# A change to a kernel

A Trainium2 kernel in raw Bass. Each change is traced through the code before it is run; then its result is given, and at the end why.

## The inputs

From the reference program:

~~~python
D_MODEL = 1024
BATCH = 1
SEQ = 256
DEPTH = 2
N_MIXERS = 2
N_MLA_LAYERS = (DEPTH + 1) // 2
N_SB_LAYERS = DEPTH // 2
BLOCK_Q = 128
EPS = 1e-6
MLA_HEADS = 8
MLA_Q_LORA = 384
MLA_KV_LORA = 256
MLA_NOPE = 128
MLA_ROPE = 64
MLA_V = 128
ROPE_THETA = 10000.0
POS_OFFSET_MAX = 4096
SB_HEADS = 8
SB_HEAD_DIM = D_MODEL // SB_HEADS
MEM_LEN = 256
MEM_HEADS = 4
MEM_HEAD_DIM = 128
D_FF = 4 * D_MODEL
NEG_BIG = -1e30
N_A_LAYERS = DEPTH // 2
N_B_LAYERS = DEPTH - N_A_LAYERS
ALPHA = (2.0 * DEPTH) ** 0.25
BETA = (8.0 * DEPTH) ** -0.25
LN_EPS = 1e-5
NEG_INF = -1e30
RET_HEADS = 4
RET_QK_DIM = D_MODEL // RET_HEADS
RET_V_DIM = 2 * D_MODEL // RET_HEADS
RET_CHUNK = 128
RET_IN = 2 * RET_HEADS * RET_QK_DIM + 2 * RET_HEADS * RET_V_DIM
NSA_HEADS = 16
NSA_GROUPS = 4
NSA_REP = NSA_HEADS // NSA_GROUPS
NSA_HEAD_DIM = D_MODEL // NSA_HEADS
N_BRANCH = 3
CMP_STRIDE = 16
CMP_LEN = 2 * CMP_STRIDE
CMP_HIDDEN = 256
SLC_BLOCK = 64
SLC_TOPK = 16
WINDOW = 512
Q_BLOCK = 128
def setup_inputs(seed=0):
    out = dict(first_inputs(seed))
    for name, value in second_inputs(seed + 1).items():
        if name != "x":
            out[name + "_2"] = value
    return out
def setup_inputs(seed=0):
    import zlib
    import numpy as np
    out = dict(_drawn_inputs(seed))
    spreads = {}
    factors = {'norm_mix': 3.725,
     'norm_cross': 8.0,
     'norm_mem': 7.554,
     'mla_g_q': 8.0,
     'mla_g_kv': 5.909,
     'ada_b_2': 3.32,
     'kv_ada_b_2': 29.213,
     'cmp_pe_2': 8.0,
     'cmp_b1_2': 62.566}
    for name, (base, spread) in spreads.items():
        noise = np.random.default_rng([zlib.crc32(name.encode()), seed]).standard_normal(out[name].shape)
        drawn = base * np.exp(spread * noise) if base else spread * noise
        out[name] = jnp.asarray(drawn.astype(out[name].dtype))
    for name, factor in factors.items():
        out[name] = (out[name] * factor).astype(out[name].dtype)
    return out
~~~

## The kernel

This version passes the check below. Parts that the changes do not touch are left out, as marked.

~~~python
import concourse.bass as bass
import numpy as np
from concourse import mybir
from contextlib import ExitStack
F32 = mybir.dt.float32
F32R = mybir.dt.float32r
I32 = mybir.dt.int32
U32 = mybir.dt.uint32
ALU = mybir.AluOpType
ACT = mybir.ActivationFunctionType
AX_X = mybir.AxisListType.X
P = 128
D = 1024
C = D // P
T = 256
TB = T // P
# ... lines 17 to 19 left out
DEPTH = 2
# ... lines 21 to 24 left out
NSA_H, NSA_G, NSA_D = 16, 4, 64
# ... lines 26 to 51 left out
MODS = DEPTH * 48 + 16
# ... lines 53 to 62 left out
def shape_constants():
# ... lines 64 to 66 left out
    iota = np.broadcast_to(np.arange(P, dtype=f), (P, P))
# ... lines 68 to 78 left out
    keep = np.concatenate([eye, iota, np.ones((P, P), f), np.zeros((P, P), f), causal,
# ... lines 80 to 90 left out
    first = np.concatenate([strict, rot, twice, rot_twice], axis=1)
# ... lines 92 to 101 left out
    return {"keep_const": np.ascontiguousarray(keep), "first_const": np.ascontiguousarray(first),
            "ret_const": np.ascontiguousarray(ret)}
class Count:
    def __init__(self):
        self.n = 0
    def up(self, k=1):
        self.n += k
        return self.n
def build(nc, I, out):
    with ExitStack() as ctx:
        def sb(name, shape, dt=F32):
            return ctx.enter_context(nc.sbuf_tensor(name, shape, dt))
        def sem(name):
            return ctx.enter_context(nc.semaphore(name))
        hT = sb("hT", [P, C, T])
        with ExitStack() as first_life:
            ring = first_life.enter_context(nc.sbuf_tensor("ring", [P, RING, PANEL], F32))
            xn = first_life.enter_context(nc.sbuf_tensor("xn", [P, C, T], F32))
            hot_rows = first_life.enter_context(nc.sbuf_tensor("hot_rows", [P, C, T], F32))
        tile_ring = sb("tile_ring", [P, RING, D])
        w_high = sb("w_high", [P, 2, D], F32R)
        w_low = sb("w_low", [P, 2, D], F32R)
        x_high = sb("x_high", [P, C, T], F32R)
        x_low = sb("x_low", [P, C, T], F32R)
        keep = sb("keep", [P, I["keep_const"].shape[1]])
# ... lines 127 to 133 stand in the diff
        route = sb("route", [P, TB, 3, P])
        spare = sb("spare", [P, 4 * T])
        slots = spare[:, 0:3 * T].rearrange("p (k t) -> p k t", t=T)
        spread = sb("spread", [P, 4 * T])
        whole = (spread, spare)
        std, rstd = spread[:, 0:2 * T], spread[:, 2 * T:4 * T]
        small = sb("small", [P, 64])
        arena = sb("arena", [P, P * T])
        mod_sums = nc.dram_tensor("mod_sums", (MODS // 2, P, 256), F32, kind="Internal").ap()
        ps = ctx.enter_context(nc.psum_tensor("ps", [P, 8, 512], F32))
# ... lines 144 to 148 left out
        ident, iota, ones, zeros = const(P), const(P), const(P), const(P)
# ... lines 150 to 155 left out
        V_LNG, V_LNB, V_KVB, V_C, V_B1 = P, P + 32, P + 64, P + 80, P + 88
        V_ADAB = 2 * P
        M_KV = 96
# ... lines 159 to 181 left out
        oT = mem(16, T)
        sq = mem(16, T)
# ... lines 184 to 186 left out
        first = mem(TB * T + 3 * P)
        strict, rot, twice, rot_twice = first[:, 0:512], first[:, 512:640], first[:, 640:768], first[:, 768:896]
# ... lines 189 to 191 left out
        lat = mem(6, T)
        relu = lat[:, 0:4, :].rearrange("p (a b) t -> p a (b t)", b=2)
# ... lines 194 to 200 left out
        mod_row = arena[0:1, 0:MODS * P]
        mod_rows = vec_rows[0:MODS, 0, :]
        whole_x = sq[:, 0:C, :]
        pos_i = sq.rearrange("p a b -> p (a b)")[:, 0:T].bitcast(I32)
        x_rows = oT.rearrange("p a b -> p (a b)").rearrange("p (s f) -> p s f", s=4)
# ... lines 206 to 236 left out
        hot_col = xn[:, :, :].rearrange("p a b -> p (a b)").rearrange("p (b t n) -> p b t n", b=2, n=P)
# ... lines 238 to 245 left out
        operand_ready = sem("operand_ready")
        dve_step = sem("dve_step")
        act_step = sem("act_step")
        stats_done = sem("stats_done")
# ... lines 250 to 255 stand in the diff
        pool_step = sem("pool_step")
        ret_loaded = sem("ret_loaded")
        c_ready = sem("c_ready")
        trig_asked = sem("trig_asked")
# ... lines 260 to 283 left out
        gate_stored = sem("gate_stored")
        routed = sem("routed")
        pick_exp = sem("pick_exp")
        row_hot = sem("row_hot")
# ... lines 288 to 293 stand in the diff
        def bank(u):
            return ps[:, u % BANKS, :]
        def bank2(u, n=T):
            return ps[:, u % BANKS, 0:2 * n].rearrange("p (a t) -> p a t", t=n)
        block = ctx.enter_context(nc.Block())
        @block.sync
        def _(sp):
            units = Count()
            bare = Count()
            issued = Count()
            freed = [None] * RING
            def panels(count, issue, free):
# ... lines 306 to 327 left out
            def columns(w, count, width=256, chunks=C):
                v = w.rearrange("(c p) n -> p c n", p=P)
                def issue(i, s):
                    sp.dma_start(ring[:, s, 0:chunks * width].rearrange("p (c n) -> p c n", n=width),
                                 v[:, :, bass.ds(i * width, width)]).then_inc(loaded[s], 16)
                panels(count, issue, by_unit())
                units.up(count)
            split, tile_freed = Count(), [None] * RING
# ... lines 336 to 372 left out
            sp.dma_start(first[:, :], I["first_const"]).then_inc(const_loaded, 16)
# ... lines 374 to 416 left out
            def cross_and_mlp(l):
# ... lines 418 to 420 left out
                if l == 1:
                    for a in range(2):
                        sp.wait_ge(mod_stored[a], 16 * MODS // 4)
# ... lines 424 to 514 left out
        def _(pool):
# ... lines 516 to 518 left out
            def modulation(w, count):
# ... lines 520 to 522 left out
                def pair(j, begun=True, ahead=True):
# ... lines 524 to 552 left out
            for l in range(DEPTH):
                n0 = TURNED_TILES[l]
                with pool.Fori(0, P // 2) as j:
                    for a in range(2):
                        pool.wait_ge(high_ready, j * 2 + (n0 + a + 1))
                        nc.gpsimd.tensor_tensor(w_low[:, a, :], whole[a][:, :], w_high[:, a, :].bitcast(F32),
                                                ALU.subtract).then_inc(low_ready, 1)
# ... lines 560 to 562 left out
                with pool.Fori(0, T // 16) as j:
                    for b in range(2):
                        pool.wait_ge(unit_done, j * 4 + (u0 + 2 * b - 2))
                        cols = slots[:, 1, bass.ds(j * 16 + b * 8, 8)].unsqueeze(2).broadcast_to([P, 8, P])
                        nc.gpsimd.tensor_tensor(hot_col[:, b, :, :], wide, cols, ALU.subtract).then_inc(col_diff, 1)
        @block.tensor
        def _(pe):
            units, operands, loads = Count(), Count(), [0] * RING
            panels = Count()
            items, outs, hidden = Count(), Count(), Count()
            split = Count()
            def slot_ready(dmas=1):
                s = panels.n % RING
                panels.up()
# ... lines 577 to 587 left out
            def wait_operand():
                pe.wait_ge(operand_ready, operands.up())
            def stream(count, body):
                if count >= 2 * RING and count % RING == 0:
                    s0, u0 = panels.n, units.n
# ... lines 593 to 600 left out
                    panels.up(count)
# ... lines 602 to 607 left out
            def feature_major(src, chunks=C):
                def body(s, u):
                    w = ring[:, s, 0:chunks * 256].rearrange("p (c n) -> p c n", n=256)
                    for f in range(2):
                        for c in range(chunks):
                            mm = nc.tensor.matmul(ps[:, u % BANKS, f * T:(f + 1) * T], w[:, c, f * P:(f + 1) * P],
                                                  src[:, c, :], start=c == 0, stop=c == chunks - 1)
                    return mm
                return body
            def token_major(src, n=256):
                def body(s, u):
                    w = ring[:, s, 0:C * n].rearrange("p (c n) -> p c n", n=n)
                    for b in range(TB):
                        for c in range(C):
                            mm = nc.tensor.matmul(ps[:, u % BANKS, b * n:(b + 1) * n], src[:, c, b * P:(b + 1) * P],
                                                  w[:, c, :], start=c == 0, stop=c == C - 1)
# ... lines 624 to 632 stand in the diff
            def sum_over(src, chunks):
                for c in chunks:
                    mm = nc.tensor.matmul(ps[:, 7, 0:T], ones, src[:, c, :], start=c == chunks[0], stop=c == chunks[-1])
                mm.then_inc(mean_done, 1)
            def out_rows(count, src, dmas=1):
                open_sums(src)
                def body(s, first):
                    w = ring[:, s, :].rearrange("p (c n) -> p c n", n=D)
                    for c in range(2):
                        for f in range(C):
                            mm = nc.tensor.matmul(ps[:, 4 + f // 2, (f % 2) * T:(f % 2 + 1) * T],
                                                  w[:, c, f * P:(f + 1) * P], src[:, first + c, :],
                                                  start=False, stop=True, skip_group_check=True)
                    return mm
                if count >= 2 * RING:
                    s0 = panels.n
# ... lines 649 to 655 left out
                    panels.up(count)
# ... lines 657 to 659 left out
            def products(dst, w_cols, a, x_chunk, first, last, **kw):
                nc.tensor.matmul(dst, w_high[:, a, w_cols], x_high[:, x_chunk, :], start=first, stop=last and bool(kw), **kw)
                nc.tensor.matmul(dst, w_high[:, a, w_cols], x_low[:, x_chunk, :], start=False, stop=last and bool(kw), **kw)
                return nc.tensor.matmul(dst, w_low[:, a, w_cols], x_high[:, x_chunk, :], start=False, stop=last, **kw)
            def split_columns(count):
                n0, u0 = split.n, units.n
                with pe.Fori(0, count // BANKS) as j:
                    for k in range(2 * BANKS):
# ... lines 668 to 671 left out
                        for c in range(C):
                            mm = products(ps[:, (u0 + q) % BANKS, a * T:(a + 1) * T], slice(c * P, (c + 1) * P), a, c,
# ... lines 674 to 677 left out
            def split_rows(src, count):
                open_sums(src)
                n0 = split.n
                with pe.Fori(0, count // RING) as j:
                    for k in range(RING):
                        pe.wait_ge(low_ready, j * RING + (n0 + k + 1))
                        for f in range(C):
                            mm = products(ps[:, 4 + f // 2, (f % 2) * T:(f % 2 + 1) * T], slice(f * P, (f + 1) * P),
# ... lines 686 to 804 left out
            def mla_scores(h, dst):
                half = slice(ROPE * (h % 2), ROPE * (h % 2) + ROPE)
                for b in range(TB):
                    blk_q = slice(b * P, (b + 1) * P)
# ... lines 809 to 814 left out
            out_rows(4, oT)
            def modulations():
                for _ in range(MODS // 16):
                    s = slot_ready()
                    for a in range(4):
                        u = open_unit()
                        nc.tensor.matmul(ps[0:1, u % BANKS, :], ones[:, 0:1], ring[:, s, a * 512:(a + 1) * 512],
# ... lines 822 to 824 left out
                nc.tensor.transpose(bank(u)[:, 0:MODS], mod_rows, ident[0:MODS, 0:MODS]).then_inc(unit_done, 1)
            def cross_and_mlp(l):
                squares([range(C)])
                squares([range(C)])
                wait_operand()
                stream(2, feature_major(xn))
# ... lines 831 to 844 left out
                out_rows(2, oT)
                if l == 1:
                    modulations()
                squares([range(C)])
# ... lines 849 to 853 left out
            squares([range(C)])
            wait_operand()
            stream(4, token_major(whole_x))
# ... lines 857 to 861 left out
                    mm = nc.tensor.matmul(dst[:, b * T:(b + 1) * T], QT[:, h, b * P:(b + 1) * P], KT[:, h, :],
                                          start=True, stop=True)
                return mm
            attend(SB_H, 1, sb_scores, turn_causal, weigh_causal(lambda h, kb: VT[:, kb, h * HD:(h + 1) * HD]))
# ... lines 866 to 875 stand in the diff
                pe.wait_ge(keys_loaded, 32 * (l + 1))
                for i in range(4):
                    u = open_unit()
# ... lines 879 to 903 left out
                def multiply(k, j, begun):
# ... lines 905 to 908 left out
                    for c in range(C):
                        mm = products(ps[:, 4 + a, 0:T], slice(c * P, (c + 1) * P), a, c, c == 0, c == C - 1)
# ... lines 911 to 946 left out
            stream(8, token_major(whole_x))
# ... lines 948 to 969 left out
            for h in range(RET_H):
                if h:
                    wait_operand()
                sum_over(oT, range(4 * h, 4 * h + 4))
            for h in range(RET_H):
                squares([range(4 * h, 4 * h + 4)])
            wait_operand()
            split_rows(oT, 2 * C)
# ... lines 978 to 984 stand in the diff
                for pair in range(2):
                    u = open_unit()
                    for e in range(2):
                        col = (2 * pair + e) * NSA_D
                        for k in range(C):
                            mm = nc.tensor.matmul(ps[0:NSA_D, u % BANKS, e * T:(e + 1) * T], w[:, k, col:col + NSA_D],
                                                  xn[:, k, :], start=k == 0, stop=k == C - 1)
                    mm.then_inc(unit_done, 1)
            for body in (feature_major(xn), token_major(xn), feature_major(xn), token_major(xn)):
# ... lines 994 to 1020 left out
            for i in range(4):
# ... lines 1022 to 1024 left out
                for r in range(2):
                    for c in range(C):
                        mm = nc.tensor.matmul(ps[:, u % BANKS, r * T:(r + 1) * T], w[:, c, r, :], xn[:, c, :],
                                              start=c == 0, stop=c == C - 1)
                mm.then_inc(unit_done, 1)
            stream(1, token_major(xn, 48))
            all_taken()
            def nsa_item(i):
                pair, e, kind = i // 6, (i // 3) % 2, i % 3
                group = 2 * (pair // 4) + e
                return pair, e, kind, group, slice(e * NSA_D, (e + 1) * NSA_D)
            def nsa_scores(i, dst):
                pair, e, kind, g, half = nsa_item(i)
                for b in range(TB):
# ... lines 1039 to 1044 left out
                    mm = nc.tensor.matmul(o, QT[half, pair, b * P:(b + 1) * P], keys, start=True, stop=True)
# ... lines 1046 to 1052 left out
            def nsa_weigh(i, pT, dst):
                pair, e, kind, g, half = nsa_item(i)
# ... lines 1055 to 1058 left out
                cols = slice(g * NSA_D, (g + 1) * NSA_D)
# ... lines 1060 to 1076 left out
        def _(act):
            stats, items, steps, relus = Count(), Count(), Count(), Count()
            split, pairs, row_highs, opens = Count(), Count(), Count(), Count()
            A = nc.scalar.activation
            def deviation(widths, eps):
                act.wait_ge(stats_done, stats.up())
# ... lines 1083 to 1095 left out
            def cross_and_mlp(l, u0, rows0):
# ... lines 1097 to 1104 left out
                def relu_of(q, j, begun):
# ... lines 1106 to 1108 left out
                    A(relu[:, q % 2, :], ps[:, (u0 + q) % BANKS, :], ACT.Relu).then_inc(unit_taken, 1)
# ... lines 1110 to 1113 left out
            def high_columns(count, u0, tail=None):
                n0, p0 = split.n, pairs.n
                def high(k, j, begun=True):
# ... lines 1117 to 1122 left out
                    A(w_high[:, k % 2, :], tile_ring[:, k % RING, :], ACT.Copy).then_inc(high_ready, 1)
                def body(j, begun=True, ahead=True):
                    for q in range(BANKS):
                        for k in (2 * q + 2, 2 * q + 3):
                            if k < 2 * BANKS or ahead:
                                high(k, j, begun)
                        if tail:
                            tail(q, j, begun)
                high(0, 0, False)
                high(1, 0, False)
# ... lines 1133 to 1140 left out
            def high_rows(src, count, rows0):
                n0, r0 = split.n, row_highs.n
                act.wait_ge(sums_open, opens.up())
                def chunk(k, j):
                    A(x_high[:, k % RING, :], src[:, j * RING + k, :], ACT.Copy).then_inc(row_high, 1)
                def body(j, begun=True, ahead=True):
                    for k in range(RING):
# ... lines 1148 to 1150 left out
                        A(w_high[:, k % 2, :], tile_ring[:, k, :], ACT.Copy).then_inc(high_ready, 1)
# ... lines 1152 to 1163 left out
            A(c_act[:, :], vecs[:, V_C:V_C + C], ACT.Silu).then_inc(c_ready, 1)
            act.wait_ge(trig_asked, 1)
            A(cosT, trig[:, 0, :], ACT.Sin)
            A(sinT, trig[:, 1, :], ACT.Sin).then_inc(trig_ready, 1)
# ... lines 1168 to 1173 left out
            act.wait_ge(unit_done, UNITS["sb"] + 4)
            high_columns(8, UNITS["sb"] + 4)
            for i in range(SB_H + 1):
                if i < SB_H:
                    a = items.n + i
                    act.wait_ge(exp_asked, a + 1)
                    A(fail[:, a % 2, :], fail[:, a % 2, :], ACT.Exp).then_inc(act_step, 1)
                    act.wait_ge(act_step, steps.up())
                    A(fail[:, a % 2, :], fail[:, a % 2, :], ACT.Ln, bias=1.0).then_inc(exp_done, 1)
                if i >= 1:
                    a = items.n + i - 1
                    act.wait_ge(tail_ready, i)
                    A(prob[:, a % 3, :], prob[:, a % 3, :], ACT.Exp).then_inc(probs_ready, 1)
            items.up(SB_H)
# ... lines 1188 to 1195 stand in the diff
                BODY = 2 * RING
                n_it = P // BODY
                def turned_tile(k):
                    b = TURN_BANKS[k % BODY % 3]
                    return ps[:, b:b + 2, :].rearrange("p a b -> p (a b)")
                def copy(k, j, begun=True):
# ... lines 1202 to 1204 left out
                    A(whole[k % 2][:, :], turned_tile(k), ACT.Copy)
                def high(k, j, begun=True):
                    if begun or k >= 2:
                        act.wait_ge(act_sums, j * BODY + (t0 + k - 1))
                    A(w_high[:, k % 2, :], turned_tile(k), ACT.Copy).then_inc(high_ready, 1)
                def gelu(k, j):
                    act.wait_ge(act_sums, j * BODY + (t0 + k + 1))
                    A(gates[:, j * BODY + k, :], ps[:, 4 + k % 2, 0:T], ACT.Gelu_apprx_tanh).then_inc(gate_stored, 1)
                def tiles(j, ahead=True):
                    for k in range(BODY):
                        if k + 2 < BODY or ahead:
                            high(k + 2, j)
# ... lines 1217 to 1219 left out
                for k in range(2):
                    copy(k, 0, begun=l > 0)
                    high(k, 0, begun=l > 0)
# ... lines 1223 to 1230 left out
                A(route[:, :, 2, :], route[:, :, 2, :], ACT.Exp).then_inc(pick_exp, 1)
                s0 = steps.n
                with act.Fori(0, T // 16) as j:
                    for b in range(2):
                        act.wait_ge(col_diff, j * 2 + (l * T // 8 + b + 1))
                        A(hot_col[:, b, :, :], hot_col[:, b, :, :], ACT.Abs).then_inc(act_step, 1)
                        act.wait_ge(act_step, j * 2 + (s0 + b + 1))
                        A(hot_col[:, b, :, :], hot_col[:, b, :, :], ACT.Relu, bias=1.0, scale=-1.0).then_inc(col_hot, 1)
# ... lines 1239 to 1241 left out
            act.wait_ge(unit_done, UNITS["retention"] + 8)
            high_columns(16, UNITS["retention"] + 8)
            act.wait_ge(unit_taken, UNITS["groups"])
            A(gT, gT, ACT.Silu).then_inc(silu_ready, 1)
# ... lines 1246 to 1254 stand in the diff
                    ins = A(cmp_hid[:, c, f, :], ps[:, 4 + 2 * c + f, 0:NSA_G * N_CMP], ACT.Gelu_apprx_tanh,
                            bias=vecs[:, V_B1 + 2 * c + f:V_B1 + 2 * c + f + 1])
            ins.then_inc(cmp_ready, 1)
            act.wait_ge(unit_taken, UNITS["route1"])
# ... lines 1259 to 1265 stand in the diff
        def _(v):
            units, steps, means, items, outs = (Count() for _ in range(5))
            operands, hidden, silus, picks = (Count() for _ in range(4))
            stds, bare = Count(), Count()
            split, row_highs = Count(), Count()
            V = nc.vector
            def settle(k=1):
                v.wait_ge(dve_step, steps.up(k))
# ... lines 1274 to 1289 left out
            def low_columns(count, op, done=unit_done, taken=unit_taken, looped=True):
                n0, u0 = split.n, units.n
                def low(k, j):
                    v.wait_ge(high_ready, j * (2 * BANKS) + (n0 + k + 1))
                    V.tensor_tensor(w_low[:, k % 2, :], tile_ring[:, k % RING, :], w_high[:, k % 2, :].bitcast(F32),
                                    ALU.subtract).then_inc(low_ready, 1)
# ... lines 1296 to 1314 left out
            def low_rows(src, count):
                n0, r0 = split.n, row_highs.n
                def chunk(k, j):
                    v.wait_ge(row_high, j * RING + (r0 + k + 1))
                    V.tensor_tensor(x_low[:, k % RING, :], src[:, j * RING + k, :], x_high[:, k % RING, :].bitcast(F32),
                                    ALU.subtract)
                def body(j, ahead=True):
                    for k in range(RING):
                        v.wait_ge(high_ready, j * RING + (n0 + k + 1))
                        V.tensor_tensor(w_low[:, k % 2, :], tile_ring[:, k, :], w_high[:, k % 2, :].bitcast(F32),
                                        ALU.subtract).then_inc(low_ready, 1)
# ... lines 1326 to 1333 left out
            def parts():
                V.tensor_copy(x_high[:, :, :], whole_x).then_inc(dve_step, 1)
                settle()
                operand(V.tensor_tensor(x_low[:, :, :], whole_x, x_high[:, :, :].bitcast(F32), ALU.subtract))
# ... lines 1338 to 1345 stand in the diff
                settle()
                for c in range(chunks):
                    ins = V.scalar_tensor_tensor(dst[:, c, :], src[:, c, :], vecs[:, col + c:col + c + 1], rstd[:, 0:T],
                                                 ALU.mult, ALU.mult)
                return ins
            def residual(panels):
                v.wait_ge(panel_used, bare.up(panels))
                for b in range(4):
                    pair = hT[:, 2 * b:2 * b + 2, :]
                    ins = V.tensor_tensor(pair, ps[:, 4 + b, :].rearrange("p (a t) -> p a t", t=T), pair, ALU.add)
                ins.then_inc(dve_step, 1)
                settle()
            def soft_pre(i, scale, bias, w=T):
# ... lines 1359 to 1362 left out
                if bias is None:
                    V.tensor_scalar(p, src, scale, None, ALU.mult).then_inc(scores_taken, 1)
                else:
                    V.scalar_tensor_tensor(p, src, scale, bias, ALU.mult, ALU.add).then_inc(scores_taken, 1)
# ... lines 1367 to 1370 left out
                V.tensor_scalar(small[:, 4 * (a % 2):4 * (a % 2) + 2], top, -1.0, None, ALU.mult).then_inc(exp_asked, 1)
            def soft_post(i, w=T, gates_of=None, one=None):
# ... lines 1373 to 1377 left out
                if one is not None:
                    V.tensor_tensor(p, p, one.rearrange("p (b k) -> p b k", k=w), ALU.mult)
                V.reciprocal(inv, total).then_inc(dve_step, 1)
                settle()
                if gates_of is not None:
                    V.tensor_tensor(inv, inv, gates_of, ALU.mult).then_inc(dve_step, 1)
                    settle()
                V.tensor_tensor(p, p, inv.unsqueeze(2).broadcast_to([P, TB, w]), ALU.mult).then_inc(probs_ready, 1)
# ... lines 1386 to 1411 left out
            def softmax_heads(n, scale, bias):
                attend(n, 1, lambda i: soft_pre(i, scale, bias), soft_post,
                       lambda i: lift_turned(i, bias is not None), lambda i: oT[:, i, :])
# ... lines 1415 to 1417 left out
            V.tensor_copy(vecs[:, :], ps[:, 0, 0:384]).then_inc(unit_taken, 1)
            take(4, copy_pair(hT))
# ... lines 1420 to 1424 left out
            V.tensor_scalar(pos_f, pos_f, inv_col, None, ALU.mult).then_inc(dve_step, 1)
            settle()
            turns, wide = pe_tmp[:, 0:T], float(1.5 * 2 ** 23)
            V.tensor_scalar(turns, pos_f, float(1.0 / (2 * np.pi)), None, ALU.mult).then_inc(dve_step, 1)
            settle()
            V.tensor_scalar(turns, turns, wide, None, ALU.add).then_inc(dve_step, 1)
            settle()
            V.tensor_scalar(turns, turns, -wide, None, ALU.add).then_inc(dve_step, 1)
# ... lines 1433 to 1436 left out
            for part in (c1, c2, c3):
                V.scalar_tensor_tensor(pos_f, turns, -part, pos_f, ALU.mult, ALU.add).then_inc(dve_step, 1)
                settle()
            over = pe_tmp[:, T:2 * T]
            V.tensor_scalar(over, pos_f, float(np.pi / 2), float(-2 * np.pi), ALU.is_gt, ALU.mult).then_inc(dve_step, 1)
            settle()
            V.scalar_tensor_tensor(trig[:, 0, :], pos_f, float(np.pi / 2), over, ALU.add, ALU.add).then_inc(dve_step, 1)
# ... lines 1444 to 1447 left out
            square(hT[:, :, :])
            operand(rms_apply(xn, hT, V_MIX))
            take(2, copy_pair(lat))
            v.wait_ge(unit_done, units.up())
# ... lines 1452 to 1458 stand in the diff
            for c in range(QC + KVC):
                a = c >= QC
                ins = V.scalar_tensor_tensor(lat[:, c, :], lat[:, c, :], vecs[:, V_GQ + c:V_GQ + c + 1],
                                             rstd[:, a * T:(a + 1) * T], ALU.mult, ALU.mult)
            operand(ins)
# ... lines 1464 to 1466 left out
            for i in range(2):
                for pair in range(2):
                    h = 4 * i + 2 * pair
# ... lines 1470 to 1473 left out
            for i in range(5):
                v.wait_ge(unit_done, units.up())
                z = bank(units.n - 1)
                if i == 0:
                    V.tensor_tensor(kpe, z[:, 0:T], cosT, ALU.mult).then_inc(dve_step, 1)
                    V.tensor_tensor(pe_tmp[:, 0:T], z[:, T:2 * T], sinT, ALU.mult).then_inc(unit_taken, 1)
                    dst = kpe
                else:
                    dst = qpe[:, i - 1, :]
                    V.tensor_tensor(dst, dst, cosT, ALU.mult).then_inc(dve_step, 1)
                    V.tensor_tensor(pe_tmp[:, 0:T], z[:, 0:T], sinT, ALU.mult).then_inc(unit_taken, 1)
                settle()
                v.wait_ge(unit_taken, units.n)
                ins = V.tensor_tensor(dst, dst, pe_tmp[:, 0:T], ALU.add)
# ... lines 1488 to 1490 left out
            operand(ins)
            softmax_heads(MLA_H, float((NOPE + ROPE) ** -0.5), causal)
            residual(4)
            def modulations():
                take(MODS // 4, lambda i, u: V.tensor_copy(mod_row[:, bass.ds(i * 512, 512)], ps[0:1, u % BANKS, :]))
                v.wait_ge(unit_done, units.up())
                z = bank(units.n - 1)
                V.tensor_tensor(mods[:, 0:M_KV], z[:, 0:M_KV], vecs[:, V_ADAB:V_ADAB + M_KV], ALU.add)
                V.tensor_tensor(mods[:, M_KV:MODS], z[:, M_KV:MODS], vecs[:, V_KVB:V_KVB + 16], ALU.add).then_inc(unit_taken, 1)
                v.wait_ge(unit_taken, units.n)
                for m in (8, 32, 56, 80, M_KV + 8):
# ... lines 1502 to 1507 stand in the diff
                square(memT)
                operand(rms_apply(mn, memT, V_MEM + 8 * l))
                take(2, copy_pair(QT))
# ... lines 1511 to 1516 left out
                square(hT[:, :, :])
                rms_apply(whole_x, hT, V_MLP + 8 * l).then_inc(dve_step, 1)
                settle()
                parts()
                assert units.n == UNITS[f"mlp{l}"]
                u0 = units.n
                def squared(i, u):
                    r = relu[:, (u - u0) % 2, :].rearrange("p (a t) -> p a t", t=T)
                    return V.tensor_tensor(h1[:, bass.ds(i * 2, 2), :], r, r, ALU.mult)
                low_columns(FF // 2, squared, unit_taken, hidden_ready)
# ... lines 1527 to 1529 left out
            square(hT[:, :, :])
            operand(rms_apply(whole_x, hT, V_MIX + 8))
            v.wait_ge(operand_ready, operands.n)
            parts()
            take(4, copy_tokens(VT))
            low_columns(8, lambda i, u: V.tensor_copy(QK[:, bass.ds(i * 2, 2), :], bank2(u)))
            def sb_pre(i):
# ... lines 1537 to 1539 left out
                V.scalar_tensor_tensor(p, ps[:, 4 + a % 2, :], float(HD ** -0.5), strict,
                                       ALU.mult, ALU.add).then_inc(scores_taken, 1)
                v.wait_ge(scores_taken, a + 1)
                V.scalar_tensor_tensor(fail[:, a % 2, :], p, -1.0, p, ALU.mult, ALU.min).then_inc(exp_asked, 1)
            def sb_post(i):
# ... lines 1545 to 1547 left out
                V.scalar_tensor_tensor(f, p, 0.0, f, ALU.max, ALU.add).then_inc(dve_step, 1)
                settle()
                for b in range(TB):
                    ins = V.tensor_tensor_scan(cum[:, b * T:(b + 1) * T][:, ::-1], ones[:, 0:1].broadcast_to([P, T]),
                                               f[:, b * T:(b + 1) * T][:, ::-1], 0.0, ALU.mult, ALU.subtract)
                ins.then_inc(dve_step, 1)
                settle()
                V.tensor_tensor(p, p, cum, ALU.add).then_inc(tail_ready, 1)
            attend(SB_H, 1, sb_pre, sb_post, lambda i: lift_turned(i, True), lambda i: oT[:, i, :])
            low_rows(oT, C)
            residual(C)
            cross_and_mlp(1)
            square(hT[:, :, :])
            rms_apply(hT, hT, V_FINAL).then_inc(dve_step, 1)
            settle()
            def modulate(m, dst=xn):
                for c in range(C):
# ... lines 1565 to 1602 stand in the diff
                    take(4, lambda i, u: V.tensor_copy(score[b][:, 4 * i:4 * i + 4, :], bank(u).rearrange("p (k n) -> p k n", n=P)))
                v.wait_ge(unit_taken, units.n)
                def top16(src, value, index, n):
                    for half in range(2):
                        lot = slice(8 * half, 8 * half + 8)
# ... lines 1608 to 1620 left out
                for b in range(TB):
# ... lines 1622 to 1624 left out
                    V.tensor_tensor(comb.rearrange("p h (a b) -> p h a b", b=TOPK),
                                    pairs[:, :, 0, :].unsqueeze(3).broadcast_to([P, PEER_H, TOPK, TOPK]),
                                    pairs[:, :, 1, :].unsqueeze(2).broadcast_to([P, PEER_H, TOPK, TOPK]),
                                    ALU.add).then_inc(dve_step, 1)
# ... lines 1629 to 1636 left out
                    for c in range(2):
                        V.tensor_tensor(equal, iota[:, 0:TOPK].unsqueeze(1).broadcast_to([P, PEER_H * TOPK, TOPK]),
                                        half_f[:, c, :].unsqueeze(2).broadcast_to([P, PEER_H * TOPK, TOPK]),
# ... lines 1640 to 1643 left out
                        V.tensor_tensor(e4, e4, idx.unsqueeze(2).broadcast_to([P, PEER_H, TOPK, TOPK]),
                                        ALU.mult).then_inc(dve_step, 1)
                        settle()
                        V.tensor_reduce(route[:, b, c, :], equal, AX_X, ALU.add).then_inc(dve_step, 1)
                        settle()
                    ins = V.tensor_tensor(route[:, b, 2, :].rearrange("p (h k) -> p h k", k=TOPK), pick_v,
                                          pick_v[:, :, 0:1].broadcast_to([P, PEER_H, TOPK]), ALU.subtract)
# ... lines 1651 to 1657 left out
                V.tensor_reduce(total, w, AX_X, ALU.add).then_inc(dve_step, 1)
# ... lines 1659 to 1661 left out
                operand(V.tensor_tensor(w, w, total.unsqueeze(3).broadcast_to([P, TB, PEER_H, TOPK]), ALU.mult))
# ... lines 1663 to 1666 left out
                def rows_of(b, t):
                    for k in range(8):
                        ins = V.tensor_scalar(hot_row[:, b, k, :], iota, slots[:, 0, bass.ds(t + k, 1)],
                                              slots[:, 2, bass.ds(t + k, 1)], ALU.is_equal, ALU.mult)
# ... lines 1671 to 1674 left out
                def weight(j, b):
                    for q in range(2):
# ... lines 1677 to 1679 left out
                        V.tensor_tensor(g, ps[:, u % BANKS, :].rearrange("p (t i) -> p i t", i=P), g,
                                        ALU.mult).then_inc(unit_taken, 1)
# ... lines 1682 to 1695 left out
            operand(modulate(0, whole_x))
            v.wait_ge(operand_ready, operands.n)
            parts()
            def rotated_or_gate(i, u):
# ... lines 1700 to 1704 left out
                wide = [t.unsqueeze(1).broadcast_to([P, 2, T]) for t in (ret_cos, ret_sin)]
                cs, sn = ret_t[:, 0, :], ret_t[:, 1, :]
                v.wait_ge(unit_taken, u)
                V.tensor_tensor(cs.rearrange("p (a t) -> p a t", t=T), z, wide[0], ALU.mult).then_inc(dve_step, 1)
                V.tensor_tensor(sn.rearrange("p (a t) -> p a t", t=T), z, wide[1], ALU.mult).then_inc(dve_step, 1)
                settle(2)
                V.tensor_tensor(QK[:, 2 * i, :], cs[:, 0:T], sn[:, T:2 * T], ALU.subtract)
                return V.tensor_tensor(QK[:, 2 * i + 1, :], sn[:, 0:T], cs[:, T:2 * T], ALU.add)
            take(8, copy_tokens(VR))
            low_columns(16, rotated_or_gate, looped=False)
            for h in range(RET_H):
                take(1, lambda _, u: V.tensor_tensor(probT[:, 0, 0:3 * P], bank(u)[:, 0:3 * P], decay[:, h, :], ALU.mult))
                take(2, lambda i, u: V.tensor_copy(oT[:, 4 * h + 2 * i:4 * h + 2 * i + 2, :], bank2(u)))
            v.wait_ge(unit_taken, units.n)
            for h in range(RET_H):
                own = oT[:, 4 * h:4 * h + 4, :]
                v.wait_ge(mean_done, means.up())
                ins = V.tensor_scalar(rstd[:, (h % 2) * T:(h % 2 + 1) * T], ps[:, 7, 0:T], 1.0 / RET_DV, None, ALU.mult)
                if h < RET_H - 1:
                    operand(ins)
                    v.wait_ge(operand_ready, operands.n)
                else:
                    ins.then_inc(dve_step, 1)
                    settle()
                V.tensor_tensor(own, own, rstd[:, (h % 2) * T:(h % 2 + 1) * T].unsqueeze(1).broadcast_to([P, 4, T]),
# ... lines 1730 to 1744 stand in the diff
                if h < RET_H - 1:
                    ins.then_inc(dve_step, 1)
# ... lines 1747 to 1758 stand in the diff
            for kT, vt in ((kT_slc, v_slc), (kT_win, v_win)):
                take(1, lambda i, u: V.tensor_copy(kT, bank2(u)))
                take(1, lambda i, u: V.tensor_copy(vt, bank2(u)))
            v.wait_ge(unit_taken, units.n)
            for c in range(2):
                for g in range(NSA_G):
                    for part in range(2):
                        src = raw[0:NSA_D, c, g, part * CMP_STRIDE:part * CMP_STRIDE + N_CMP * CMP_STRIDE]
                        rows16 = slice(part * CMP_STRIDE * N_CMP, (part + 1) * CMP_STRIDE * N_CMP)
                        ins = V.tensor_tensor(
                            blk[0:NSA_D, c, g, rows16].rearrange("p (l n) -> p l n", n=N_CMP),
                            src.rearrange("p (n l) -> p l n", l=CMP_STRIDE),
                            peT[:, c, part * CMP_STRIDE:(part + 1) * CMP_STRIDE].unsqueeze(2).broadcast_to([NSA_D, CMP_STRIDE, N_CMP]),
                            ALU.add)
            operand(ins)
# ... lines 1774 to 1777 left out
            operand(modulate(48))
# ... lines 1779 to 1781 left out
            scale = float(NSA_D ** -0.5)
            def nsa_pre(i):
                if i % 3 == 2:
                    soft_pre(i, scale, cmp_bias, N_CMP)
                else:
                    soft_pre(i, scale, causal)
            def nsa_post(k):
                pair, e, kind = k // 6, (k // 3) % 2, k % 3
                head = 8 * (pair // 4) + 4 * e + pair % 4
                branch = (1, 2, 0)[kind]
                small_kind = kind == 2
# ... lines 1793 to 1799 stand in the diff
            for b in range(TB):
                take(2, lambda i, u: V.tensor_copy(x_rows[:, b, 512 * i:512 * i + 512], bank(u)))
NAMES = ["x", "mem", "positions", "norm_mix", "norm_cross", "norm_mem", "norm_mlp", "norm_final", "mla_w_dkv",
         "mla_g_q", "mla_g_kv", "mla_w_uq", "mla_w_ukv", "mla_w_o", "sb_w_qkv", "sb_w_o", "xa_w_q", "xa_w_kv",
# ... lines 1804 to 1818 left out
~~~

## The check

Each version is built for the chip and then run in the instruction-level simulator with its race detector on. The run must end, and the outputs must be finite and agree with the reference within bounds. A version can fail by a data race, a semaphore race, a deadlock, NaN or inf, wrong values, a read of memory that it has not written, or a refusal by the build. The simulator fills memory that was never written with NaN and refuses most reads of bytes that still belong to an earlier tile.

## Change 1, to the kernel above

~~~diff
--- before.py
+++ after.py
@@ -127,7 +127,8 @@
         vecs = sb("vecs", [P, 3 * P])
         pe_rows = sb("pe_rows", [2 * CMP_LEN, NSA_D])
         peT = sb("peT", [NSA_D, 2, CMP_LEN])
-        mods = sb("mods", [P, MODS])
+        mods = sb("mods", [P, MODS + 3 * C])
+        shifts = mods[:, MODS:]
         c_act = sb("c_act", [P, C])
         cmp_w2 = sb("cmp_w2", [P, 2, 2, NSA_D])
         cmp_w2k = sb("cmp_w2k", [P, 2, 2, NSA_D])
@@ -250,6 +251,10 @@
         mean_done = sem("mean_done")
         std_ready = sem("std_ready")
         vecs_cleared = sem("vecs_cleared")
+        centered = sem("centered")
+        squared = sem("squared")
+        normed = sem("normed")
+        modulated = sem("modulated")
         mods_loaded = sem("mods_loaded")
         mod_loaded = [sem(f"mod_loaded{a}") for a in range(2)]
         mod_stored = [sem(f"mod_stored{a}") for a in range(2)]
@@ -288,6 +293,7 @@
         col_diff = sem("col_diff")
         col_hot = sem("col_hot")
         stored = sem("stored")
+        BANK_ORDER = (3, 0, 1, 2)
         TURN_BANKS = (0, 2, 6)
         def turned(b):
             return ps[:, (6, 3)[b % 2], :]
@@ -624,9 +630,12 @@
                     return mm
                 return body
             def squares(parts):
-                wait_operand()
+                if len(parts) > 1:
+                    wait_operand()
                 for a, chunks in enumerate(parts):
                     for c in chunks:
+                        if len(parts) == 1 and (c - chunks[0]) % 2 == 0:
+                            wait_operand()
                         mm = nc.tensor.matmul(ps[:, 7, a * T:(a + 1) * T], ones, sq[:, c, :],
                                               start=c == chunks[0], stop=c == chunks[-1])
                 mm.then_inc(stats_done, 1)
@@ -866,10 +875,20 @@
             split_rows(oT, C)
             cross_and_mlp(1)
             squares([range(C)])
+            norms = Count()
             def layer_norm():
-                wait_operand()
-                sum_over(hT, range(C))
-                squares([range(C)])
+                for b in BANK_ORDER:
+                    wait_operand()
+                    for c in (2 * b, 2 * b + 1):
+                        mm = nc.tensor.matmul(ps[:, 7, 0:T], ones, hT[:, c, :], start=c == 2 * BANK_ORDER[0],
+                                              stop=c == 2 * BANK_ORDER[-1] + 1)
+                mm.then_inc(mean_done, 1)
+                for b in range(C // 2):
+                    pe.wait_ge(squared, norms.n * C // 2 + b + 1)
+                    for c in (2 * b, 2 * b + 1):
+                        mm = nc.tensor.matmul(ps[:, 7, 0:T], ones, sq[:, c, :], start=c == 0, stop=c == C - 1)
+                mm.then_inc(stats_done, 1)
+                norms.up()
             def peer(l):
                 wait_operand()
                 split_columns(8)
@@ -978,7 +997,7 @@
             layer_norm()
             peer(0)
             layer_norm()
-            wait_operand()
+            pe.wait_ge(modulated, norms.n * C)
             for c in range(2):
                 s = slot_ready()
                 w = ring[:, s, :].rearrange("p (c n) -> p c n", n=256)
@@ -1188,8 +1207,23 @@
             high_rows(oT, C, ROWS["sb"])
             cross_and_mlp(1, UNITS["mlp1"], ROWS["mlp1"])
             deviation([D], eps_rms)
-            def layer_norm():
+            norms = Count()
+            def layer_norm(m=None, high=False):
+                n = norms.up() - 1
+                for b in range(C // 2):
+                    act.wait_ge(centered, n * C // 2 + b + 1)
+                    pair = slice(2 * b, 2 * b + 2)
+                    A(sq[:, pair, :], hT[:, pair, :], ACT.Square).then_inc(squared, 1)
                 deviation([D], eps_ln)
+                if m is None:
+                    return
+                for c in range(C):
+                    act.wait_ge(normed, n * C + c + 1)
+                    by = dict(bias=shifts[:, n * C + c:n * C + c + 1], scale=mods[:, m + 8 + c:m + 9 + c])
+                    ins = A((whole_x if high else xn)[:, c, :], hT[:, c, :], ACT.Identity, **by)
+                    if high:
+                        ins = A(x_high[:, c, :], hT[:, c, :], ACT.Identity, **by)
+                    ins.then_inc(modulated, 1)
             def peer(l):
                 high_columns(8, UNITS[f"route{l}"])
                 t0, n0 = l * P, split.n
@@ -1246,9 +1280,9 @@
             for h in range(RET_H):
                 deviation([RET_DV], eps_ln)
             high_rows(oT, 2 * C, ROWS["retention"])
-            layer_norm()
+            layer_norm(24, high=True)
             peer(0)
-            layer_norm()
+            layer_norm(M_KV)
             for c in range(2):
                 act.wait_ge(panel_used, ROWS["compression"] + 4 * (c + 1))
                 for f in range(2):
@@ -1259,7 +1293,7 @@
             A(gate, gate, ACT.Sigmoid).then_inc(silu_ready, 1)
             exponentials(3 * NSA_H, lambda i: N_CMP if i % 3 == 2 else T)
             opens.up()
-            layer_norm()
+            layer_norm(48 + 24, high=True)
             peer(1)
             layer_norm()
         @block.vector
@@ -1338,8 +1372,9 @@
             def operand(ins):
                 operands.up()
                 return ins.then_inc(operand_ready, 1)
-            def square(src, chunks=slice(0, C)):
-                operand(V.tensor_tensor(sq[:, chunks, :], src, src, ALU.mult))
+            def square(src, first=0, chunks=C):
+                for c in range(0, chunks, 2):
+                    operand(V.tensor_tensor(sq[:, first + c:first + c + 2, :], src[:, c:c + 2, :], src[:, c:c + 2, :], ALU.mult))
             def rms_apply(dst, src, col, chunks=C):
                 v.wait_ge(std_ready, stds.up())
                 V.reciprocal(rstd[:, 0:T], std[:, 0:T]).then_inc(dve_step, 1)
@@ -1452,7 +1487,7 @@
             V.tensor_copy(kpe[0:ROPE, :], ps[0:ROPE, (units.n - 1) % BANKS, T:2 * T])
             V.tensor_copy(lat[:, 4, :], ps[:, (units.n - 1) % BANKS, 0:T]).then_inc(unit_taken, 1)
             v.wait_ge(unit_taken, units.n)
-            square(lat[:, 0:5, :], slice(0, 5))
+            operand(V.tensor_tensor(sq[:, 0:5, :], lat[:, 0:5, :], lat[:, 0:5, :], ALU.mult))
             v.wait_ge(std_ready, stds.up())
             V.reciprocal(rstd[:, :], std[:, :]).then_inc(dve_step, 1)
             settle()
@@ -1502,6 +1537,15 @@
                     ins = V.tensor_scalar(mods[:, m:m + 8], mods[:, m:m + 8], 1.0, None, ALU.add)
                 ins.then_inc(dve_step, 1)
                 settle()
+                after = [(n, m, slice(n * C, (n + 1) * C)) for n, m in enumerate((24, M_KV, 48 + 24))]
+                for n, m, cols in after:
+                    ins = V.tensor_tensor(shifts[:, cols], vecs[:, V_LNB + 8 * n:V_LNB + 8 * n + 8], mods[:, m + 8:m + 16], ALU.mult)
+                ins.then_inc(dve_step, 1)
+                settle()
+                for n, m, cols in after:
+                    ins = V.tensor_tensor(shifts[:, cols], shifts[:, cols], mods[:, m:m + 8], ALU.add)
+                ins.then_inc(dve_step, 1)
+                settle()
             def cross_and_mlp(l):
                 square(hT[:, :, :])
                 rms_apply(xn, hT, V_CROSS + 8 * l)
@@ -1565,38 +1609,42 @@
                     ins = V.tensor_scalar(dst[:, c, :], hT[:, c, :], mods[:, m + 8 + c:m + 9 + c], mods[:, m + c:m + c + 1],
                                           ALU.mult, ALU.add)
                 return ins
-            def layer_norm(g, n, panels):
+            def layer_norm(g, n, panels, high=False):
                 V.tensor_scalar(hT[:, :, :], hT[:, :, :], ALPHA, None, ALU.mult).then_inc(dve_step, 1)
                 settle()
                 v.wait_ge(panel_used, bare.up(panels))
-                for c in range(C):
-                    ins = V.scalar_tensor_tensor(hT[:, c, :], ps[:, 4 + c // 2, (c % 2) * T:(c % 2 + 1) * T],
-                                                 mods[:, g + c:g + c + 1], hT[:, c, :], ALU.mult, ALU.add)
-                operand(ins)
+                for b in BANK_ORDER:
+                    for c in (2 * b, 2 * b + 1):
+                        ins = V.scalar_tensor_tensor(hT[:, c, :], ps[:, 4 + b, (c % 2) * T:(c % 2 + 1) * T],
+                                                     mods[:, g + c:g + c + 1], hT[:, c, :], ALU.mult, ALU.add)
+                    operand(ins)
                 v.wait_ge(operand_ready, operands.n)
                 v.wait_ge(mean_done, means.up())
                 V.tensor_scalar(rstd[:, T:2 * T], ps[:, 7, 0:T], 1.0 / D, None, ALU.mult).then_inc(dve_step, 1)
                 settle()
-                V.tensor_tensor(hT[:, :, :], hT[:, :, :], rstd[:, T:2 * T].unsqueeze(1).broadcast_to([P, C, T]),
-                                ALU.subtract).then_inc(dve_step, 1)
-                settle()
-                square(hT[:, :, :])
+                mean = rstd[:, T:2 * T].unsqueeze(1).broadcast_to([P, 2, T])
+                for b in range(C // 2):
+                    pair = hT[:, 2 * b:2 * b + 2, :]
+                    V.tensor_tensor(pair, pair, mean, ALU.subtract).then_inc(centered, 1)
                 v.wait_ge(std_ready, stds.up())
                 V.reciprocal(rstd[:, 0:T], std[:, 0:T]).then_inc(dve_step, 1)
                 settle()
                 for c in range(C):
-                    ins = V.scalar_tensor_tensor(hT[:, c, :], hT[:, c, :], vecs[:, V_LNG + 8 * n + c:V_LNG + 8 * n + c + 1],
-                                                 rstd[:, 0:T], ALU.mult, ALU.mult)
-                ins.then_inc(dve_step, 1)
-                settle()
+                    V.scalar_tensor_tensor(hT[:, c, :], hT[:, c, :], vecs[:, V_LNG + 8 * n + c:V_LNG + 8 * n + c + 1],
+                                           rstd[:, 0:T], ALU.mult, ALU.mult).then_inc(normed, 1)
+                if n < 3:
+                    for c in range(C):
+                        v.wait_ge(modulated, n * C + c + 1)
+                        if high:
+                            ins = V.tensor_tensor(x_low[:, c, :], whole_x[:, c, :], x_high[:, c, :].bitcast(F32), ALU.subtract)
+                    if high:
+                        operand(ins)
+                v.wait_ge(normed, n * C + C)
                 for c in range(C):
                     ins = V.tensor_scalar(hT[:, c, :], hT[:, c, :], vecs[:, V_LNB + 8 * n + c:V_LNB + 8 * n + c + 1],
                                           None, ALU.add)
                 return ins
             def peer(l):
-                modulate(48 * l + 24, whole_x).then_inc(dve_step, 1)
-                settle()
-                parts()
                 low_columns(8, copy_pair(pqT))
                 take(4, lambda i, u: V.tensor_copy(keysT[:, 4 * i:4 * i + 4, :], bank(u).rearrange("p (k n) -> p k n", n=P)))
                 for b in range(TB):
@@ -1730,15 +1778,14 @@
                                 ALU.subtract).then_inc(dve_step, 1)
                 settle()
             v.wait_ge(silu_ready, silus.up())
-            square(oT[:, 0:4, :], slice(0, 4))
+            square(oT[:, 0:4, :], 0, 4)
             for h in range(RET_H):
                 own = oT[:, 4 * h:4 * h + 4, :]
                 v.wait_ge(std_ready, stds.up())
                 V.reciprocal(rstd[:, 0:T], std[:, 0:T]).then_inc(dve_step, 1)
                 settle()
                 if h < RET_H - 1:
-                    nxt = slice(4 * h + 4, 4 * h + 8)
-                    square(oT[:, nxt, :], nxt)
+                    square(oT[:, 4 * h + 4:4 * h + 8, :], 4 * h + 4, 4)
                 V.tensor_tensor(own, own, rstd[:, 0:T].unsqueeze(1).broadcast_to([P, 4, T]), ALU.mult).then_inc(dve_step, 1)
                 settle()
                 ins = V.tensor_tensor(own, own, gT[:, 4 * h:4 * h + 4, :], ALU.mult)
@@ -1747,12 +1794,11 @@
                     settle()
             operand(ins)
             low_rows(oT, 2 * C)
-            layer_norm(16, 0, 2 * C).then_inc(dve_step, 1)
+            layer_norm(16, 0, 2 * C, high=True).then_inc(dve_step, 1)
             settle()
             peer(0)
             layer_norm(40, 1, P).then_inc(dve_step, 1)
             settle()
-            operand(modulate(M_KV))
             for c in range(2):
                 take(2, lambda i, u: V.tensor_copy(raw[0:NSA_D, c, 2 * i:2 * i + 2, :],
                                                    ps[0:NSA_D, u % BANKS, :].rearrange("p (a t) -> p a t", t=T)))
@@ -1793,7 +1839,7 @@
                 soft_post(k, N_CMP if small_kind else T, gate[:, :, 3 * head + branch], cmp_one if small_kind else None)
             attend(3 * NSA_H, 6, nsa_pre, nsa_post, lambda k: lift_turned(k, True, N_CMP if k % 3 == 2 else T),
                    lambda k: oT[:, k // 6, :])
-            layer_norm(48 + 16, 2, 4).then_inc(dve_step, 1)
+            layer_norm(48 + 16, 2, 4, high=True).then_inc(dve_step, 1)
             settle()
             peer(1)
             operand(layer_norm(48 + 40, 3, P))
~~~

### Trace

1. The hunks in order.
 - `mods` grows by 24 columns (96 bytes a partition), and `shifts` is `mods[:, 112:136]`.
 - Four semaphores are new: `centered`, `squared`, `normed`, `modulated`. `BANK_ORDER = (3, 0, 1, 2)` is new.
 - PE `squares`: with one part it waits for an operand at every even chunk. Bank 7, `sq`.
 - PE `layer_norm`: four operand waits, sums over `hT` in order 6,7,0..5, then `sq` pairs under `squared`. Bank 7.
 - PE before compression: `wait_operand()` becomes a wait on `modulated`.
 - ScalarE `layer_norm`: squares `hT` into `sq`, then optionally writes `xn`, or `whole_x` and `x_high`. Its calls get m = 24, M_KV, 72, none.
 - VectorE `square`: one operand per chunk pair; the latent square becomes one explicit operand.
 - VectorE `modulations`: fills `shifts`.
 - VectorE `layer_norm`: bank order, `centered`, `normed`, `x_low`, late LNB add. `peer` loses `modulate` and `parts`.
 - Retention squares use `first, chunks`; `operand(modulate(M_KV))` goes.

2. Do operand counts still pair? `square(hT[:, :, :])` runs c = 0,2,4,6 and gives 4 increments; `squares([range(C)])` waits at c = 0,2,4,6. `square(memT)` is the same. In retention, `square(oT[:, 0:4, :], 0, 4)` gives 2, and `range(4h, 4h+4)` waits at offsets 0 and 2. For h=3, `sq[:, 12:14]` and `sq[:, 14:16]` are written, inside 16. The latent square keeps one increment; the PE call for it is in the left-out lines, and its two output halves fit `len(parts) > 1`, which waits once. In `layer_norm`, VectorE gives 4 and PE takes 4; the squares no longer use operands on either side. In `peer`, PE takes one before `split_columns(8)` and `if high: operand(ins)` gives one, for n=0 and n=2. Before compression both sides lose one. Counts agree.

3. Bank 7 is both an output accumulator (4 + 3) and the statistics bank. Can PE start the mean there while VectorE still reads it? VectorE begins with b=3, chunks 6 and 7, both from bank 7, and only then runs `operand(ins)`. PE's first matmul follows that wait. The later VectorE reads are banks 4, 5, 6. PE's start is at c == 6 and its stop at c == 2*2+1 = 5, the first and last matmul in that order. `BANK_ORDER` is what closes this.

4. Does the square sum overwrite the mean too early? VectorE reads `ps[:, 7, 0:T]`, settles, then emits `centered`; ScalarE waits for it and emits `squared`; PE waits for that. The read precedes the write. ScalarE's `deviation` reads bank 7 after `stats_done`, and the next bank 7 write needs a later VectorE operand, past `std_ready`.

5. The shorter lead in `squares` lets PE write bank 7 after only the first pair is squared. Who could still read bank 7? `residual` reads banks 4 to 7 and settles before the next `square`. In retention, VectorE waits `std_ready` for head h before squaring h+1, and reads the last mean with a settle before head 0's squares. The two consecutive squares in `cross_and_mlp` are separated by `rms_apply`, which waits `std_ready`. Closed.

6. Semaphore values. For n=0, `centered` and `squared` targets are 1..4; n=1: 5..8; n=3: 13..16. PE's `norms.n * C // 2 + b + 1` gives the same, since 8n//2 = 4n and `norms.up()` comes last. `normed` runs 1..8, 9..16, up to 32. `modulated` runs 1..8, 9..16, 17..24; with `high`, only the second activation increments. PE's wait before compression is 2*8 = 16, which the M_KV call reaches. Each semaphore has one incrementing engine, in order.

7. VectorE read-after-write without settles. The centred `hT` is read again at the gain step. Between them stands `v.wait_ge(std_ready, ...)`, which follows `stats_done`, all four `squared` and all four `centered`. The Trainium skill (VectorE: DVE Perf Modes) says that the drain does not make a same-engine read safe and a semaphore does; this chain supplies it. The LNB add reads gained `hT` after `v.wait_ge(normed, n * C + C)`, which also covers n=3. `rstd[:, 0:T]` is settled after the reciprocal.

8. LNB is added in place while ScalarE reads `hT`. For n < 3 VectorE waits `modulated` up to 8n+8 first, even when not `high`. For n=3 ScalarE reads `hT` only for Square, done before `std_ready`. Closed.

9. `whole_x` is `sq[:, 0:C, :]`. ScalarE writes Square output there, PE reads it, then ScalarE overwrites it with the modulated value. `deviation` lies between and waits `stats_done`, attached to PE's last square matmul; the Trainium skill (TensorE) says matmuls complete in program order. Safe.

10. `ring`, `xn`, `hot_rows` are given back before `tile_ring` to `x_low` are allocated, so `x_high` and `x_low` may share bytes with them, and `hot_col` is a view of `xn`. Who still reads these? ScalarE's writes follow `normed`, hence `mean_done`, hence all earlier matmuls, including `split_rows` at n=0 and the hot products at n=1. The DMA gating of the rings is in the left-out lines; the old writes of these bytes stood at the same phase. After n=1, PE reads `xn` under `modulated`; VectorE's later `modulate(48)` writes it having waited the same value. `x_low` reads `whole_x` and `x_high` after `modulated`, so PE's one operand also covers ScalarE's `x_high`.

11. `spread` holds `std` and `rstd` and is also `whole[0]`, which ScalarE fills in `peer`. ScalarE has waited all 8 `normed` first, so the `rstd` reads are over.

12. Values. `shifts` = LNB·scale + shift, with `mods[:, m+8:m+16]` already raised by 1: m+8 = 32, 104, 80 are in the list `(8, 32, 56, 80, M_KV + 8)`. ScalarE gives scale·(gained) + `shifts`, equal to scale·(gained + LNB) + shift. LNB columns are 160:184, filled by the early copy into `vecs`. Both in-place stages settle. `shifts` columns 0:24 are all written before use. Rounding differs by fp32 ulps only.

13. Legality: Square and Identity take SBUF operands, with `[P, 1]` bias and scale pointers; an F32R ScalarE output already occurs for `w_high`. The local function `squared` lives inside VectorE's `cross_and_mlp` only, where the semaphore is not used. Space growth is 96 bytes.

14. Is there a cycle? VectorE waits mean, ScalarE waits `centered`, PE waits `squared`, ScalarE waits stats, VectorE waits std, ScalarE waits `normed`, VectorE waits `modulated`. Each wait is met by an earlier step of the chain. No cycle.

15. No fault is found. The riskiest access is PE's early mean into bank 7, closed by reading b=3 first and `operand(ins)` after its two chunks; next is the `whole_x` overwrite of `sq`, closed by `stats_done`. What remains is unseen lines and routing choices sensitive to rounding. The forecast is a pass.

Verdict before the run: it passes the check (chance of passing: 85 in 100).

### Result

The version passed the check.

## Why change 1 passed

A near version failed with a data race:

~~~text
PsumBankConflict: PSUM bank conflict (core 0): PE WRITE(ps) and the earlier DVE READ(ps) both use PSUM bank 7, partitions 0-31, and nothing orders them: the earlier instruction is DVE instruction #894 and engine PE is only synchronized with DVE instructions through #889.
[cut]
~~~

From that version to this one:

~~~diff
--- before.py
+++ after.py
@@ -294,4 +294,5 @@
         col_hot = sem("col_hot")
         stored = sem("stored")
+        BANK_ORDER = (3, 0, 1, 2)
         TURN_BANKS = (0, 2, 6)
         def turned(b):
@@ -877,8 +878,9 @@
             norms = Count()
             def layer_norm():
-                for b in range(C // 2):
+                for b in BANK_ORDER:
                     wait_operand()
                     for c in (2 * b, 2 * b + 1):
-                        mm = nc.tensor.matmul(ps[:, 7, 0:T], ones, hT[:, c, :], start=c == 0, stop=c == C - 1)
+                        mm = nc.tensor.matmul(ps[:, 7, 0:T], ones, hT[:, c, :], start=c == 2 * BANK_ORDER[0],
+                                              stop=c == 2 * BANK_ORDER[-1] + 1)
                 mm.then_inc(mean_done, 1)
                 for b in range(C // 2):
@@ -1612,9 +1614,9 @@
                 settle()
                 v.wait_ge(panel_used, bare.up(panels))
-                for c in range(C):
-                    ins = V.scalar_tensor_tensor(hT[:, c, :], ps[:, 4 + c // 2, (c % 2) * T:(c % 2 + 1) * T],
-                                                 mods[:, g + c:g + c + 1], hT[:, c, :], ALU.mult, ALU.add)
-                    if c % 2 == 1:
-                        operand(ins)
+                for b in BANK_ORDER:
+                    for c in (2 * b, 2 * b + 1):
+                        ins = V.scalar_tensor_tensor(hT[:, c, :], ps[:, 4 + b, (c % 2) * T:(c % 2 + 1) * T],
+                                                     mods[:, g + c:g + c + 1], hT[:, c, :], ALU.mult, ALU.add)
+                    operand(ins)
                 v.wait_ge(operand_ready, operands.n)
                 v.wait_ge(mean_done, means.up())
~~~

The tightest place is PSUM bank 7 in `layer_norm`. It holds projection chunks 6 and 7, which VectorE reads as `ps[:, 4 + b, ...]` with b = 3. It also receives the mean that PE accumulates in `ps[:, 7, 0:T]`. The change lets PE start that mean after the first of four operand increments instead of after all eight chunks.

`BANK_ORDER = (3, 0, 1, 2)` keeps this right. VectorE reads bank 7 first, and `operand(ins)` follows chunk 7, so the increment that admits PE's first write comes after both reads. The remaining chunks come from banks 4, 5 and 6.

The near version walked c from 0 to 7 and signalled after chunk 1. The message has PE synchronized through DVE #889 while DVE #894 reads bank 7. If #889 is chunk 1, then #894 is chunk 6, the first read of bank 7. In that version only the last of the four increments came after those reads. The kernel before the change was protected by one `operand(ins)` after all eight chunks.

The deciding rule comes from the message and from the Trainium skill's PSUM page: two engines must be ordered per bank and quadrant, not per address. PE's `start` and `stop` follow the same tuple, so chunk 6 opens the sum and chunk 5 closes it. The chip itself was not run.

The trace in hindsight. The forecast was right. Step 3 decided it: it asked about bank 7's double use and closed it with the read order and `operand(ins)`, which the near version's message confirms. Step 4's "the next bank 7 write needs a later VectorE operand" is not fully shown for n=1: the first PE writes after `pe.wait_ge(modulated, norms.n * C)` go to `ps[:, u % BANKS, ...]`, and the compression sums that reach bank 7 are in left-out lines. The ordering holds either way, since ScalarE raises `modulated` to 16 only after `deviation`. Step 2's latent-square pairing and step 10's ring gating rested on left-out lines; the pass settles both for the simulator. Other recounts agree: `centered` 5 to 8 at n=1, `modulated` up to 24, LNB columns 160:184.

To carry over. When one wait for a whole pass is split into per-part signals, check that every read of a PSUM bank the consumer will overwrite comes before the signal that admits that overwrite, and that matmul `start` and `stop` follow the new order.
